# Earlier routing ranks, repacked first-pass token transposes and a narrower first wait in the expert passes

A Trainium2 kernel in raw Bass, reviewed for correctness before it was run.

## The reference

~~~python
import math
import jax, jax.numpy as jnp
from jax import lax
import numpy as np
D_MODEL = 1024
BATCH = 1
SEQ = 1024
DEPTH = 1
CHUNK = 64
D_MIX = D_MODEL
D_CONV = D_MIX // 2
CONV_GROUPS = 8
CONV_WIDTH = 31
HEAD_DIM = 64
N_HEADS = (D_MIX - D_CONV) // HEAD_DIM
N_KV = 2
GROUP = N_HEADS // N_KV
WINDOW = 128
WINDOW_CHUNKS = WINDOW // CHUNK
IN_COLS = 2 * D_CONV + N_HEADS * HEAD_DIM + 2 * N_KV * HEAD_DIM
N_EXPERTS = 32
TOP_K = 4
D_FF = D_MODEL
SWIGLU_LIMIT = 7.0
SWIGLU_ALPHA = 1.702
EXPERT_BLOCK = 128
EPS = 1e-5
kernel_name = "hybrid_conformer_swa_sink_moe_block"
def rms_norm(x, g):
    xf = x.astype(jnp.float32)
    y = xf * lax.rsqrt(jnp.mean(xf * xf, axis=-1, keepdims=True) + EPS)
    return (y * g.astype(jnp.float32)).astype(x.dtype)
def layer_norm(x, g, b):
    xf = x.astype(jnp.float32)
    mu = jnp.mean(xf, axis=-1, keepdims=True)
    var = jnp.mean(jnp.square(xf - mu), axis=-1, keepdims=True)
    y = (xf - mu) * lax.rsqrt(var + EPS)
    return (y * g.astype(jnp.float32) + b.astype(jnp.float32)).astype(x.dtype)
def conformer_conv_group(a, conv_w, conv_b, ln_g, ln_b):
    val, gate = a[..., :D_CONV], a[..., D_CONV:]
    z = val * jax.nn.sigmoid(gate)
    z = lax.conv_general_dilated(
        z, conv_w[:, None, :].astype(z.dtype), window_strides=(1,),
        padding=[(CONV_WIDTH - 1, 0)],
        dimension_numbers=("NWC", "WIO", "NWC"),
        feature_group_count=D_CONV) + conv_b
    z = layer_norm(z, ln_g, ln_b)
    return jax.nn.silu(z)
def swa_sink_attention(q, k, v, q_norm_g, k_norm_g, sinks):
    B, S, _ = q.shape
    NC = S // CHUNK
    q = rms_norm(q.reshape(B, S, N_HEADS, HEAD_DIM), q_norm_g)
    k = rms_norm(k.reshape(B, S, N_KV, HEAD_DIM), k_norm_g)
    q = q.reshape(B, NC, CHUNK, N_KV, GROUP, HEAD_DIM)
    k = k.reshape(B, NC, CHUNK, N_KV, HEAD_DIM)
    v = v.reshape(B, NC, CHUNK, N_KV, HEAD_DIM)
    def band(t):
        parts = []
        for j in range(WINDOW_CHUNKS - 1, -1, -1):
            shifted = jnp.concatenate([jnp.zeros_like(t[:, :j]), t[:, :NC - j]], axis=1) if j > 0 else t
            parts.append(shifted)
        return jnp.concatenate(parts, axis=2)
    kb, vb = band(k), band(v)
    scale = 1.0 / math.sqrt(HEAD_DIM)
    s = jnp.einsum("bnqhgd,bnkhd->bnhgqk", q, kb,
                   preferred_element_type=jnp.float32) * scale
    chunk_id = jnp.arange(NC)[:, None]
    key_chunk_offset = (WINDOW_CHUNKS - 1) - jnp.arange(WINDOW)[None, :] // CHUNK
    valid = chunk_id >= key_chunk_offset
    s = jnp.where(valid[None, :, None, None, None, :], s, jnp.finfo(jnp.float32).min)
    sink = sinks.astype(jnp.float32).reshape(N_KV, GROUP)[None, None, :, :, None, None]
    m = jnp.maximum(jnp.max(s, axis=-1, keepdims=True), sink)
    e = jnp.exp(s - m)
    p = e / (jnp.sum(e, axis=-1, keepdims=True) + jnp.exp(sink - m))
    o = jnp.einsum("bnhgqk,bnkhd->bnqhgd", p.astype(vb.dtype), vb)
    return o.reshape(B, S, N_HEADS * HEAD_DIM)
def clamped_swiglu_expert(xb, w1, b1, w2, b2):
    h = xb @ w1 + b1
    x_glu = jnp.minimum(h[..., :D_FF], SWIGLU_LIMIT)
    x_lin = jnp.clip(h[..., D_FF:], -SWIGLU_LIMIT, SWIGLU_LIMIT)
    act = x_glu * jax.nn.sigmoid(SWIGLU_ALPHA * x_glu) * (x_lin + 1.0)
    return act @ w2 + b2
def moe(xf, router_w, router_b, w1, b1, w2, b2):
    T, D = xf.shape
    logits = (xf @ router_w).astype(jnp.float32) + router_b.astype(jnp.float32)
    top_val, top_idx = lax.top_k(logits, TOP_K)
    gates = jax.nn.softmax(top_val, axis=-1)
    A = T * TOP_K
    e_flat = top_idx.reshape(A)
    order = jnp.argsort(e_flat, stable=True)
    e_sorted = e_flat[order]
    counts = jnp.bincount(e_flat, length=N_EXPERTS)
    start = jnp.cumsum(counts) - counts
    padded = (counts + EXPERT_BLOCK - 1) // EXPERT_BLOCK * EXPERT_BLOCK
    pad_end = jnp.cumsum(padded)
    pad_start = pad_end - padded
    dest_sorted = pad_start[e_sorted] + (jnp.arange(A) - start[e_sorted])
    n_blocks = -(-A // EXPERT_BLOCK) + N_EXPERTS
    P = n_blocks * EXPERT_BLOCK
    slot_token = jnp.zeros((P,), jnp.int32).at[dest_sorted].set((order // TOP_K).astype(jnp.int32))
    block_expert = jnp.minimum(
        jnp.searchsorted(pad_end, jnp.arange(n_blocks) * EXPERT_BLOCK, side="right"),
        N_EXPERTS - 1)
    def run_block(args):
        tok, e = args
        return clamped_swiglu_expert(xf[tok], w1[e], b1[e], w2[e], b2[e])
    ys = lax.map(run_block, (slot_token.reshape(n_blocks, EXPERT_BLOCK), block_expert))
    ys = ys.reshape(P, D)
    dest = jnp.zeros((A,), jnp.int32).at[order].set(dest_sorted.astype(jnp.int32))
    y_assign = ys[dest].reshape(T, TOP_K, D)
    return jnp.einsum("tk,tkd->td", gates.astype(y_assign.dtype), y_assign)
def setup_inputs(seed: int = 0) -> dict:
    key = jax.random.key(seed)
    ks = jax.random.split(key, 20)
    f32 = jnp.float32
    nrm = lambda k, shape, s: jax.random.normal(k, shape, f32) * s
    return {
        "x": nrm(ks[0], (BATCH, SEQ, D_MODEL), 1.0),
        "norm1_g": 1.0 + nrm(ks[1], (D_MODEL,), 0.02),
        "w_in": nrm(ks[2], (D_MODEL, IN_COLS), D_MODEL ** -0.5),
        "conv_w": nrm(ks[3], (CONV_WIDTH, D_CONV), CONV_WIDTH ** -0.5),
        "conv_b": nrm(ks[4], (D_CONV,), 0.02),
        "conv_ln_g": 1.0 + nrm(ks[5], (D_CONV,), 0.02),
        "conv_ln_b": nrm(ks[6], (D_CONV,), 0.02),
        "q_norm_g": 1.0 + nrm(ks[7], (HEAD_DIM,), 0.02),
        "k_norm_g": 1.0 + nrm(ks[8], (HEAD_DIM,), 0.02),
        "sinks": nrm(ks[9], (N_HEADS,), 1.0),
        "w_out": nrm(ks[10], (D_MIX, D_MODEL), D_MIX ** -0.5),
        "norm2_g": 1.0 + nrm(ks[11], (D_MODEL,), 0.02),
        "router_w": nrm(ks[12], (D_MODEL, N_EXPERTS), D_MODEL ** -0.5),
        "router_b": nrm(ks[13], (N_EXPERTS,), 0.01),
        "w1": nrm(ks[14], (N_EXPERTS, D_MODEL, 2 * D_FF), D_MODEL ** -0.5),
        "b1": nrm(ks[15], (N_EXPERTS, 2 * D_FF), 0.02),
        "w2": nrm(ks[16], (N_EXPERTS, D_FF, D_MODEL), D_FF ** -0.5),
        "b2": nrm(ks[17], (N_EXPERTS, D_MODEL), 0.02),
    }
def reference(x, norm1_g, w_in, conv_w, conv_b, conv_ln_g, conv_ln_b, q_norm_g,
              k_norm_g, sinks, w_out, norm2_g, router_w, router_b, w1, b1, w2, b2):
    B, S, D = x.shape
    h = x
    for _ in range(DEPTH):
        u = rms_norm(h, norm1_g)
        proj = u @ w_in
        c0 = 2 * D_CONV
        c1 = c0 + N_HEADS * HEAD_DIM
        c2 = c1 + N_KV * HEAD_DIM
        conv_out = conformer_conv_group(proj[..., :c0], conv_w, conv_b, conv_ln_g, conv_ln_b)
        attn_out = swa_sink_attention(proj[..., c0:c1], proj[..., c1:c2], proj[..., c2:],
                                      q_norm_g, k_norm_g, sinks)
        mixed = jnp.concatenate([conv_out, attn_out], axis=-1)
        h = h + mixed @ w_out
        v = rms_norm(h, norm2_g).reshape(B * S, D)
        h = h + moe(v, router_w, router_b, w1, b1, w2, b2).reshape(B, S, D)
    return h
_drawn_inputs = setup_inputs
def setup_inputs(seed=0):
    import zlib
    import numpy as np
    out = dict(_drawn_inputs(seed))
    spreads = {}
    factors = {'q_norm_g': 6.055, 'k_norm_g': 3.577, 'sinks': 4.121, 'b1': 5.498, 'b2': 6.289}
    for name, (base, spread) in spreads.items():
        noise = np.random.default_rng([zlib.crc32(name.encode()), seed]).standard_normal(out[name].shape)
        drawn = base * np.exp(spread * noise) if base else spread * noise
        out[name] = __import__('jax').numpy.asarray(drawn.astype(out[name].dtype))
    for name, factor in factors.items():
        out[name] = (out[name] * factor).astype(out[name].dtype)
    return out
~~~

## The kernel before

This version passed the check below.

Parts that the change does not touch are left out, as marked.

~~~python
from contextlib import ExitStack
import numpy as np
import concourse.bass as bass
from concourse import mybir
P = 128
SEQ, D = 1024, 1024
NT = SEQ // P
KD = D // P
D_CONV, WIDTH = 512, 31
CT = D_CONV // P
PAD = WIDTH - 1
HD, NH, NKV = 64, 8, 2
GROUP = NH // NKV
QKV = NH * HD + 2 * NKV * HD
CHUNK = 64
WIN = 3 * CHUNK
NE, TOPK, FF = 32, 4, 1024
MT = FF // P
SLOTS = 256
WIDTHS = [128, 136, 144, 152, 176, 192, 256]
QG_ROWS = 32
QUADS = (SLOTS - P) // QG_ROWS
TQ = 64
QMAX = NE + SEQ * TOPK // SLOTS
QROW = D // 4 + NE
ROW = 4 * QROW
LIMIT, ALPHA, EPS = 7.0, 1.702, 1e-5
NEG = -1.0e30
HALF = 512
BANK_PAIRS = ((0, 2), (1, 3))
def hybrid_block(nc, x, norm1_g, w_in, conv_w, conv_b, conv_ln_g, conv_ln_b, q_norm_g, k_norm_g, sinks,
                 w_out, norm2_g, router_w, router_b, w1, b1, w2, b2, out):
    f32, bf16, i32, u32 = mybir.dt.float32, mybir.dt.bfloat16, mybir.dt.int32, mybir.dt.uint32
    ALU, ACT, AX = mybir.AluOpType, mybir.ActivationFunctionType, mybir.AxisListType
# ... lines 35 to 37 left out
    rows_d = nc.dram_tensor("token_rows", [SEQ, ROW], f32, kind="Internal").ap()
    quads_d = rows_d.rearrange("s (q c) -> (s q) c", q=4)
    out_q = out2.rearrange("s (q c) -> (s q) c", q=4)
    with ExitStack() as ctx:
        ctx.enter_context(nc.allow_non_contiguous_dma(reason="small constants"))
        def sb(name, shape, dt=f32):
            return ctx.enter_context(nc.sbuf_tensor(name, shape, dt))
        def sem(name):
            return ctx.enter_context(nc.semaphore(name))
        KW = 256
# ... lines 48 to 77 left out
        S = part(9.5, NH, WIN)
# ... lines 79 to 132 left out
        top8 = sb("top8", [P, 8])
        ix8 = sb("ix8", [P, 8], u32)
        ixf = sb("ixf", [P, 8])
        mk = sb("mk", [P, 2, NE])
        eg = sb("eg", [P, NE])
        gg = sb("gg", [P, NE])
        gs = sb("gs", [P, 4])
        Mb = sb("Mb", [P, NT, NE], bf16)
        Mf = sb("Mf", [P, NT, NE])
        pos = sb("pos", [P, NT, NE])
        nE = sb("nE", [P, NE])
        rka = sb("rka", [P, NT, NE])
        rkd = sb("rkd", [P, NT, NE])
        rank = sb("rank", [P, NT, NE])
        cand = sb("cand", [P, 5, P])
        given = sb("given", [P, P])
        least = sb("least", [P, P])
        iota_c = sb("iota_c", [P, P])
        dead = sb("dead", [P, 1])
        wraps = sb("wraps", [P, 1])
        place = sb("place", [P, TQ])
# ... lines 154 to 182 left out
        bank = [ctx.enter_context(nc.psum_tensor(f"bank{b}", [P, HALF], f32)) for b in range(8)]
# ... lines 184 to 202 left out
        lvar, lrs, ln_mm, cn_done, mix_ready = (sem(n) for n in ("lvar", "lrs", "ln_mm", "cn_done", "mix_ready"))
        wo_mm, h_half, h_ready, h_sq, h_rs, v_ready = (sem(n) for n in (
            "wo_mm", "h_half", "h_ready", "h_sq", "h_rs", "v_ready"))
        vt_mm, vt_ev, lg_mm, lg_neg, eg_ready, gate_ready, mask_ready, lt_mm, lt_ev, fold_ready = (
            sem(n) for n in ("vt_mm", "vt_ev", "lg_mm", "lg_neg", "eg_ready", "gate_ready", "mask_ready", "lt_mm", "lt_ev",
                             "fold_ready"))
        y_ready = sem("y_ready")
        row_out = [sem(f"row_out{i}") for i in range(2)]
        h_out = [sem(f"h_out{i}") for i in range(4)]
        rank_mm, diag_ready, tab_mm, tab_ready = (sem(n) for n in ("rank_mm", "diag_ready", "tab_mm", "tab_ready"))
        w1_in = [sem(f"w1_in{c}") for c in range(2)]
        w2_in = [sem(f"w2_in{c}") for c in range(2)]
        oh_ready, idx_mm, idx_ready = sem("oh_ready"), sem("idx_mm"), sem("idx_ready")
        gath_in = [sem(f"gath_in{h}") for h in range(2)]
        first_tok_ready = sem("first_tok_ready")
        quad_in, g2_in, spots_ready, spread_mm, idx_q_ready = (sem(n) for n in (
            "quad_in", "g2_in", "spots_ready", "spread_mm", "idx_q_ready"))
        xt_mm, xt_ev, cur_ready = sem("xt_mm"), sem("xt_ev"), sem("cur_ready")
        hid_mm, hid_free, g1_ready, sg_ready, sg_free, act_ready = (sem(n) for n in (
# ... lines 222 to 226 left out
        N_ROWS, N_SMALL = 10, 4
        ATTN = range(NT)
        EARLY, UNITS = 2, 2 * CT
# ... lines 230 to 232 left out
        def store_rows(sp, t):
            sp.wait_ge(h_ready, t + 1)
            sp.dma_start(out2[t * P:(t + 1) * P, :], hb[:, t % 4, :]).then_inc(h_out[t % 4], 16)
            sp.wait_ge(gate_ready, t + 1)
            sp.dma_start(rows_d[t * P:(t + 1) * P, :], vrow[:, t % 2, :]).then_inc(row_out[t % 2], 16)
        def expert(w, e):
            return w[e] if isinstance(e, int) else w[ds(e, 1), :, :].rearrange("e a b -> (e a) b")
        def load_w1(sp, c, e):
            src = expert(w1, e)
            for side in range(2):
                lo = side * FF + c * HALF
                sp.dma_start(w1_sb[:, :, lo:lo + HALF],
                             src[:, lo:lo + HALF].rearrange("(k p) n -> p k n", p=P)).then_inc(w1_in[c], 16)
        def load_w2(sp, c, e):
            src = expert(w2, e)
            sp.dma_start(w2_sb[:, :, c * HALF:(c + 1) * HALF],
                         src[:, c * HALF:(c + 1) * HALF].rearrange("(k p) n -> p k n", p=P)).then_inc(w2_in[c], 16)
        def load_b2(sp, e):
            src = b2[e:e + 1, :] if isinstance(e, int) else b2[ds(e, 1), :]
            sp.dma_start(b2_rows, src.to_broadcast([P, D])).then_inc(b2_in, 16)
            for j in range(4):
                sp.dma_start(b2_q[j * QG_ROWS:(j + 1) * QG_ROWS, :],
                             src[:, j * (D // 4):(j + 1) * (D // 4)].to_broadcast([QG_ROWS, D // 4])).then_inc(b2_in, 16)
        @block.sync
        def _(sp):
            def rows(v, n):
                return v.rearrange("(r c) -> r c", r=n)
            def load_x(ts):
                for t in ts:
                    sp.dma_start(xin[:, t, :], x2[t * P:(t + 1) * P, :]).then_inc(x_in[t], 16)
            def load_cv(i, lo, n):
                for side in range(2):
                    at = side * D_CONV + lo
# ... lines 266 to 281 left out
            for dst, src in as_rows:
                sp.dma_start(dst, src).then_inc(rows_in, 16)
            load_x(range(4, NT))
            for dst, src in small:
                sp.dma_start(dst, src).then_inc(small_in, 16)
            load_cv(1, P, D_CONV - P)
            sp.dma_start(w_qkv, w_in[:, 2 * D_CONV:].rearrange("(k p) n -> p k n", p=P)).then_inc(wqkv_in, 16)
            sp.wait_ge(val_mm, UNITS - EARLY)
            sp.dma_start(w_o[:, 0:CT, :], w_out[0:D_CONV, :].rearrange("(k p) n -> p k n", p=P)).then_inc(wo_in, 16)
            for g in range(NKV):
                lo = D_CONV + g * GROUP * HD
                sp.dma_start(w_o[g * HD:(g + 1) * HD, CT:KD, :],
                             w_out[lo:lo + GROUP * HD, :].rearrange("(j p) n -> p j n", p=HD)).then_inc(wo_in, 16)
            sp.wait_ge(conv_done, 2)
            sp.dma_start(g2_row, norm2_g.rearrange("(o n) -> o n", o=1).to_broadcast([P, D])).then_inc(g2_in, 16)
            for t in range(NT):
                if t >= 2:
                    sp.wait_ge(h_ready, t - 1)
                sp.dma_start(xh[:, t % 2, :], x2[t * P:(t + 1) * P, :]).then_inc(xh_in[t % 2], 16)
                if t == 3:
# ... lines 302 to 363 left out
        def _(pool):
            own = [0]
            def link(ins):
                own[0] += 1
                ins.then_inc(pool_own, 1)
                pool.wait_ge(pool_own, own[0])
            def rsqrt_mean(dst, src, n, done):
                w = src.shape[-1]
                link(pool.tensor_scalar(src, src, 1.0 / n, EPS, ALU.mult, ALU.add))
                pool.tensor_tensor(dst, src, mhalf[:, 0:w], ALU.pow).then_inc(done, 1)
            link(pool.memset(ident[:], 0.0))
            link(pool.affine_select(out=ident[:], in_=ident[:], compare_op=ALU.not_equal, fill=1.0, base=0,
# ... lines 376 to 426 left out
            for t in range(NT):
                pool.wait_ge(h_sq, t + 1)
                rsqrt_mean(rs[:, 2, t:t + 1], ss[:, 2, t:t + 1], D, h_rs)
            for i in range(2):
                pool.wait_ge(row_out[i], 16 * (NT // 2))
            gather_first(pool)
            for i in range(4):
                pool.wait_ge(h_out[i], 16 * (NT // 4))
            link(pool.memset(zeros, 0.0))
            for i, landed in enumerate((added, quad_added)):
# ... lines 437 to 442 left out
            def landed(pool, q):
                pool.wait_ge(added, q * 16 + 16)
                pool.wait_ge(quad_added, pool.snap(wide, min_val=0, max_val=QMAX) * (16 * QUADS) + 16)
            with pool.Fori(0, n_pass) as q:
                over = pool.value_load(tabI[0:1, ds(q + TQ, 1)])
# ... lines 448 to 463 left out
        def act_pass(a, q):
            q8 = a.snap(q * 8)
            q2 = a.snap(q * 2)
            for m in range(MT):
                a.wait_ge(g1_ready, q8 + m + 1)
                a.wait_ge(sg_free, q8 + m + 1)
                a.activation(sg[:, m % 2, :], g1[:, m % 2, :], ACT.Sigmoid, scale=ALPHA).then_inc(sg_ready, 1)
            def take_rows(b):
                a.wait_ge(yt_mm, q2 + b + 1)
                if b == 0:
                    a.wait_ge(cur_ready, q + 1)
                    a.wait_ge(all_landed, q + 1)
                lo = b * HALF
                a.activation(ytok[:, lo:lo + HALF], bank[4 + b][:], ACT.Copy, scale=gate_cur[:, 0:1]).then_inc(yt_ev, 1)
            def take_quads():
                a.wait_ge(yq_mm, q + 1)
# ... lines 480 to 487 left out
        def _(a):
# ... lines 489 to 517 left out
            def take_val(i, src):
                a.activation(valb[:, i % 2, :], src[:], ACT.Copy).then_inc(glu_ev, 1)
            def tap_zero(i):
                c, h = divmod(i, 2)
# ... lines 522 to 534 left out
            def take_kv(s):
# ... lines 536 to 539 left out
                a.activation(sq[:, HALF:HALF + P], bank[5][:, 0:P], ACT.Square)
                a.activation(vv[:, s, :], bank[5][:, P:2 * P], ACT.Copy).then_inc(kv_ev, 1)
            def take_qT(s):
                a.wait_ge(qt_mm, s + 1)
# ... lines 544 to 574 left out
            def take_PT(s):
                for g in range(NKV):
                    a.wait_ge(pt_mm, 3 * s + g + 1)
                    a.activation(PTc[:, g * GROUP:(g + 1) * GROUP, :],
                                 bank[g][:].rearrange("p (j q) -> p j q", j=GROUP), ACT.Copy).then_inc(pt_ev, 1)
                a.wait_ge(pt_mm, 3 * s + 3)
                a.activation(PTp, bank[older_bank(s)][:].rearrange("p (j q) -> p j q", j=NH), ACT.Copy
# ... lines 582 to 632 left out
            def h_square(t):
                a.wait_ge(h_ready, t + 1)
                if t >= 1:
                    a.wait_ge(h_sq, t)
                a.activation(hsq, hb[:, t % 4, :], ACT.Square, accum_out=ss[:, 2, t:t + 1]
                             ).then_inc(h_sq, 1)
            def take_vT(t, sides=(0, 1)):
                if t >= 1:
                    a.wait_ge(lt_mm, t)
                for b in sides:
                    a.wait_ge(vt_mm, 2 * t + b + 1)
                    a.activation(vT[:, 4 * b:4 * b + 4, :], bank[4 + b][:].rearrange("p (k q) -> p k q", k=4),
                                 ACT.Copy).then_inc(vt_ev, 1)
            def take_lT(t):
                a.wait_ge(lt_mm, t + 1)
                a.activation(lgT[:], bank[6][:, 0:P], ACT.Copy).then_inc(lt_ev, 1)
            def gate_exp(t):
                a.wait_ge(lg_neg, t + 1)
# ... lines 651 to 661 left out
                    take_PT(NT - 1)
                    swish(1)
                if 1 <= t < NT - 1:
                    gate_exp(t - 1)
            take_vT(NT - 1, (0,))
            gate_exp(NT - 2)
            h_square(NT - 1)
            take_lT(NT - 1)
            gate_exp(NT - 1)
            a.wait_ge(h_sq, NT)
            for h in range(2):
                a.wait_ge(gath_in[h], 16)
                a.activation(first_tok[:, h, :].rearrange("p (k q r) -> p q k r", k=KD, q=4),
                             gath[:, h, :].rearrange("p (q c) -> p q c", q=4)[:, :, 0:D // 4]
                             .rearrange("p q (k r) -> p q k r", k=KD), ACT.Copy
                             ).then_inc(first_tok_ready, 1)
            for i in range(2):
                a.wait_ge(h_out[i], 16 * (NT // 4))
            for i in range(4):
                a.wait_ge(xt_mm, i + 1)
                for k in (2 * i, 2 * i + 1):
                    last = a.activation(xT[:, k, :], bank[6 + i % 2][:, (k % 2) * SLOTS:(k % 2 + 1) * SLOTS], ACT.Copy)
                last.then_inc(xt_ev, 1)
            a.sem_inc(yq_ev, 1)
            a.wait_ge(tab_ready, 1)
            n_pass = a.value_load(tabI[0:1, 3 * TQ:3 * TQ + 1], min_val=NE, max_val=QMAX)
            with a.Fori(0, n_pass) as q:
                act_pass(a, q)
        OWN = 32
        FIRST_Q = SLOTS + 8
        def take_codes(v):
            return v.tensor_copy(idf[:], bank[2][:, SLOTS:SLOTS + 4])
        def take_idx(v, dst):
            codes = idf[:].rearrange("p (h c) -> p c h", c=2)
            return v.scalar_tensor_tensor(dst, codes[:, 0], float(P), codes[:, 1], ALU.mult, ALU.add)
        def dve_pass(v, q, e, e_next, prep, one_hots):
# ... lines 698 to 705 left out
            def hidden_a(m):
                r = m % 2
                if m >= 2:
                    v.wait_ge(act_ready, q8 + (m - 1))
                v.wait_ge(hid_mm, q8 + m + 1)
                v.tensor_scalar(g1[:, r, :], bank[r][:, 0:SLOTS], b1c[:, m:m + 1], LIMIT, ALU.add, ALU.min
                                ).then_inc(g1_ready, 1)
                v.tensor_scalar(l1[:, r, :], bank[r][:, SLOTS:], b1c[:, MT + m:MT + m + 1], LIMIT + 1.0,
                                ALU.add, ALU.min).then_inc(hid_free, 1)
            def hidden_b(m):
                r = m % 2
                v.wait_ge(sg_ready, q8 + m + 1)
                own[0] += 1
                v.tensor_tensor(tt[:, r, :], g1[:, r, :], sg[:, r, :], ALU.mult).then_inc(dve_loop, 1)
# ... lines 720 to 726 left out
            for m in range(1, MT):
# ... lines 728 to 732 left out
                if m == 2:
# ... lines 734 to 739 left out
                    v.tensor_tensor(spots[:], idxf[:].unsqueeze(2).to_broadcast([P, 2, 4]),
                                    quad[:].unsqueeze(1).to_broadcast([P, 2, 4]), ALU.mult).then_inc(spots_ready, 1)
                if m == 3:
                    v.wait_ge(spread_mm, q + 2)
                    v.tensor_scalar(idx_q[:], bank[6][:, 16:24], 4.0, quad_id[:], ALU.mult, ALU.add
                                    ).then_inc(idx_q_ready, 1)
                if m == 4:
                    v.wait_ge(all_landed, q + 1)
                    v.tensor_copy(idx_cur[:], idx_pass[:, 0:1])
                    v.tensor_copy(idxq_cur[:], idxq_pass[:])
                    v.tensor_copy(gq_cur[:], gq_pass[:])
                    link(v.tensor_copy(gate_cur[:], gate_pass[:]))
                    v.sem_inc(cur_ready, 1)
            hidden_b(MT - 1)
            v.wait_ge(quad_in, q * 128 + 128)
            for g in range(8):
                ins = v.transpose(xT[:, :, g * 32:(g + 1) * 32], gath_q[:, g, 0:D // 4].rearrange("p (k r) -> p k r", k=KD))
                if g % 2 == 1:
                    ins.then_inc(xt_ev, 1)
            next_gates = gath_q[:, :, ds(e_next + D // 4, 1)].rearrange("p g o -> p (g o)")
            v.tensor_copy(gq_pass[:], next_gates[:, QUADS:])
            link(v.tensor_tensor(gsel[:], next_gates[:, 0:QUADS], quad[:], ALU.mult))
            link(v.tensor_reduce(gate_pass[:], gsel[:], AX.X, ALU.add))
            v.sem_inc(dve_loop, OWN - own[0])
            v.wait_ge(b2_in, q * 80 + 80)
# ... lines 765 to 775 left out
        def _(v):
# ... lines 777 to 806 left out
            v.tensor_copy(cols[:, KD:30], bank[3][:, KD:30])
            v.tensor_copy(cols[:, CW:CW + CT * WIDTH], bank[3][:, CW:CW + CT * WIDTH]).then_inc(cols_done, 1)
            for g in range(KD + 1, 2 * KD, 2):
                take_uT(g)
            v.wait_ge(consts, 1)
            v.wait_ge(fold_ready, 1)
            link(v.tensor_tensor(lg[:], fold[:], iota_e[:], ALU.mult))
            link(v.tensor_reduce(tc[:, 0:1], lg[:], AX.X, ALU.add))
            link(v.tensor_scalar(tc[:, 1:2], qcol[:], tc[:, 0:1], float(SLOTS // NE), ALU.subtract, ALU.mult))
            v.wait_ge(small_in, 16 * N_SMALL)
            v.wait_ge(cols_done, 1)
            for k in range(KD):
                v.tensor_scalar(rw[:, k, :], rw[:, k, :], col(G2 + k), None, ALU.mult)
            v.wait_ge(b1_mm, 1)
            link(v.tensor_copy(b1T[:], bank[2][:]))
            b1v = b1T[:].rearrange("p (e s) -> p e s", e=NE)
            v.tensor_scalar_add(b1v[:, :, MT:], b1v[:, :, MT:], 1.0).then_inc(b1_done, 1)
            SPLIT = 16
            taps = [(0, 0, 1, j) for j in range(1, 1 + SPLIT)]
            taps += [(0, 0, 2, j) for j in range(1 + SPLIT, WIDTH)]
            taps += [(0, 1, 2, j) for j in range(1, 1 + SPLIT)]
            for c in range(1, CT):
                for h in range(2):
                    taps += [(c, h, h + 1, j) for j in range(1, WIDTH)]
            def tap(c, lo, hi, j):
                v.wait_ge(first_tap, 2 * c + hi)
                lo, n = lo * HALF, (hi - lo) * HALF
                out_ = cT[:, c, lo:lo + n]
# ... lines 835 to 843 left out
            def norm_qk(s, blocks):
# ... lines 845 to 855 left out
                v.tensor_tensor(qn[:, GROUP], qs[:, HALF:HALF + P].rearrange("p (g d) -> p g d", g=NKV),
                                r[:, NH:10].unsqueeze(2).to_broadcast([P, NKV, HD]), ALU.mult).then_inc(qn_ready, 1)
            def softmax_a(s):
                v.wait_ge(s_ev, 4 * s + 4)
                link(v.tensor_reduce(mx[:], S, AX.X, ALU.max))
                link(v.tensor_tensor(mx[:], mx[:], sink[:], ALU.max))
                v.tensor_scalar_mul(nmx[:], mx[:], -1.0)
                v.tensor_tensor(sd[:], sink[:], mx[:], ALU.subtract).then_inc(m_ready, 1)
            def softmax_b(s):
                v.wait_ge(e_ready, s + 1)
                link(v.tensor_tensor(den[:], den[:], es[:], ALU.add))
                v.reciprocal(rden[:], den[:]).then_inc(rden_ready, 1)
            def center(h):
                v.wait_ge(mean_mm, h + 1)
                for c in range(CT):
                    t_ = cT[:, c, h * HALF:(h + 1) * HALF]
                    v.tensor_tensor(t_, t_, bank[5][:], ALU.subtract).then_inc(cen_done, 1)
            def deviation(h):
                v.wait_ge(var_mm, h + 1)
# ... lines 875 to 910 left out
            def residual(t, sides=(0, 1)):
                v.wait_ge(xh_in[t % 2], 16 * (t // 2 + 1))
                if t >= 4:
                    v.wait_ge(h_out[t % 4], 16 * (t // 4))
                for b in sides:
                    v.wait_ge(wo_mm, 2 * t + b + 1)
                    v.tensor_tensor(hb[:, t % 4, b * HALF:(b + 1) * HALF], bank[mixed_bank(t) + b][:],
                                    xh[:, t % 2, b * HALF:(b + 1) * HALF], ALU.add).then_inc(h_ready if b else h_half, 1)
            def norm_v(t):
                v.wait_ge(h_rs, t + 1)
# ... lines 921 to 930 left out
            def route(t):
# ... lines 932 to 939 left out
                for k in range(1, TOPK):
                    dst = Mf[:, t, :] if k == TOPK - 1 else mk[:, k % 2, :]
                    link(v.scalar_tensor_tensor(dst, iota_e[:], ixf[:, k:k + 1], mk[:, (k - 1) % 2, :],
                                                ALU.is_equal, ALU.add))
                v.tensor_copy(Mb[:, t, :], Mf[:, t, :]).then_inc(mask_ready, 1)
                v.wait_ge(eg_ready, t + 1)
                link(v.tensor_tensor(gg[:], eg[:], Mf[:, t, :], ALU.mult))
                link(v.tensor_reduce(gs[:, 1:2], gg[:], AX.X, ALU.add))
                link(v.reciprocal(gs[:, 2:3], gs[:, 1:2]))
                v.tensor_scalar(vrow[:, t % 2, :].rearrange("p (q c) -> p q c", q=4)[:, :, D // 4:],
                                gg[:].unsqueeze(1).to_broadcast([P, 4, NE]), gs[:, 2:3], None, ALU.mult).then_inc(gate_ready, 1)
            for t in range(NT - 1):
                residual(t)
                if t == 0:
                    softmax_b(NT - 1)
                    deviation(1)
                    rescale(1)
                norm_v(t)
                if t >= 1:
                    route(t - 1)
            residual(NT - 1, (0,))
            route(NT - 2)
            residual(NT - 1, (1,))
            v.wait_ge(lt_mm, NT - 1)
            v.wait_ge(vt_mm, 2 * NT)
            v.tensor_copy(vT[:, 4:8, :], bank[5][:].rearrange("p (k q) -> p k q", k=4)).then_inc(vt_ev, 1)
            norm_v(NT - 1)
            route(NT - 1)
            v.wait_ge(rank_mm, 1)
            pos_mm = bank[0][:, 0:NT * NE].rearrange("p (t e) -> p t e", e=NE)
            link(v.tensor_copy(nE[:], bank[0][:, NT * NE:NT * NE + NE]))
            link(v.scalar_tensor_tensor(rka[:, :, 0], tokid[:], nE[:, 0:1], pos_mm[:, :, 0], ALU.add, ALU.subtract))
            link(v.tensor_tensor(rkd[:, :, 0], pos_mm[:, :, 0], rka[:, :, 0], ALU.subtract))
            link(v.tensor_tensor(rkd[:, :, 0], rkd[:, :, 0], Mf[:, :, 0], ALU.mult))
            link(v.tensor_tensor(r8[:], rka[:, :, 0], rkd[:, :, 0], ALU.add))
            def prep(ranks, base):
                return v.tensor_scalar(r8[:], ranks, base, None, ALU.subtract)
            def one_hots():
                for t in range(NT):
                    last = v.tensor_scalar(onehot[:, t, :], iota_s[:], r8[:, t:t + 1], None, ALU.is_equal)
                last.then_inc(oh_ready, 1)
            one_hots()
            v.tensor_copy(pos[:], pos_mm)
            v.wait_ge(idx_mm, 1)
            link(take_codes(v))
            take_idx(v, idx_next[:]).then_inc(idx_ready, 1)
            take_idx(v, idxf[:])
            ROUNDS = P // NE
            left, tier, circ, keys, hits = (cand[:, i, :] for i in range(5))
            EXPERT, BASE, OWN_KEY, OWN_CIRC, AT, RUN, WRAP, TIER, PACK = range(9)
            def t1(c):
                return tc[:, c:c + 1]
# ... lines 992 to 1016 left out
            for i, c in enumerate((EXPERT, TIER, PACK, BASE)):
                last = v.tensor_scalar(diag[:, i * TQ:(i + 1) * TQ], place[:], t1(c), None, ALU.mult)
            last.then_inc(diag_ready, 1)
            v.wait_ge(tab_mm, 1)
            v.tensor_copy(tabI[:, 0:3 * TQ], bank[1][:, 0:3 * TQ])
            v.tensor_copy(baseB[:], bank[1][:, 3 * TQ:4 * TQ])
            v.tensor_scalar(tabI[:, 3 * TQ + 1:3 * TQ + 2], wraps[:], 0.0, 1.0, ALU.is_gt, ALU.add)
            v.tensor_scalar(tabI[:, 3 * TQ:3 * TQ + 1], dead[:], -1.0, float(P), ALU.mult, ALU.add).then_inc(tab_ready, 1)
            for h in range(2):
                v.wait_ge(gath_in[h], 16)
            v.tensor_copy(gate_pass[:], gath[:, 0, D // 4:D // 4 + 1])
            v.tensor_scalar(spots[:, 0, :], quad[:], idxf[:, 1:2], None, ALU.mult)
            v.tensor_scalar(spots[:, 1, :], quad[:], gath[:, 1, D // 4:D // 4 + 1], None, ALU.mult).then_inc(spots_ready, 1)
            v.sem_inc(hid_free, 2)
            v.sem_inc(sg_free, 2)
            link(v.tensor_tensor(rka[:], tokid[:].unsqueeze(2).to_broadcast([P, NT, NE]), pos[:], ALU.subtract))
            link(v.tensor_tensor(rka[:], rka[:], nE[:].unsqueeze(1).to_broadcast([P, NT, NE]), ALU.add))
            link(v.tensor_tensor(rkd[:], pos[:], rka[:], ALU.subtract))
            link(v.tensor_tensor(rkd[:], rkd[:], Mf[:], ALU.mult))
            link(v.tensor_tensor(rank[:], rka[:], rkd[:], ALU.add))
            v.wait_ge(spread_mm, 1)
            v.tensor_scalar(idx_q[:, QUADS:], bank[2][:, FIRST_Q:FIRST_Q + QUADS], 4.0, quad_id[:], ALU.mult, ALU.add)
            link(v.tensor_copy(gq_pass[:], bank[2][:, FIRST_Q + QUADS:FIRST_Q + 2 * QUADS]))
            for i in range(4):
                v.wait_ge(h_out[i], 16 * (NT // 4))
            v.wait_ge(tab_ready, 1)
            n_pass = v.value_load(tabI[0:1, 3 * TQ:3 * TQ + 1], min_val=NE, max_val=QMAX)
            with v.Fori(0, n_pass) as q:
                e = v.value_load(tabI[0:1, ds(q, 1)])
                e_next = v.value_load(tabI[0:1, ds(q + 1, 1)])
                dve_pass(v, q, e, e_next, prep, one_hots)
        def pe_pass(pe, q, n, halves, slots_to_tokens):
            mm = pe.matmul
            q2, q4, q8 = pe.snap(q * 2), pe.snap(q * 4 + 4), pe.snap(q * 8)
            q16, q32 = pe.snap(q * 16 + 16), pe.snap(q * 32 + 32)
            for m in range(MT):
                if m % 4 == 0:
                    pe.wait_ge(w1_in[m // 4], q32)
                pe.wait_ge(hid_free, q8 + m + 1)
                for side in range(2):
                    lo = side * FF + m * P
                    for k in range(KD):
                        if m == 0 and side == 0 and k == 0:
                            pe.wait_ge(xt_ev, q4)
                        last = mm(bank[m % 2][:, side * SLOTS:side * SLOTS + n],
                                  w1_sb[:, k, lo:lo + P], xT[:, k, 0:n],
                                  start=k == 0, stop=k == KD - 1)
                last.then_inc(hid_mm, 1)
                if m == 1:
                    slots_to_tokens(q + 2, halves)
                if m == 3:
                    pe.wait_ge(spots_ready, q + 2)
                    mm(bank[6][:, 16:24], copies[:], spots[:].rearrange("p h g -> p (h g)"), start=True,
                       stop=True).then_inc(spread_mm, 1)
            def down_rows(b):
                pe.wait_ge(w2_in[b], q16)
                pe.wait_ge(yt_ev, q2)
                for m in range(MT):
                    if b == 0:
                        pe.wait_ge(act_ready, q8 + m + 1)
                    last = mm(bank[4 + b][:], act[:, m, 0:P], w2_sb[:, m, b * HALF:(b + 1) * HALF],
                              start=m == 0, stop=m == MT - 1)
# ... lines 1079 to 1097 left out
        def _(pe):
            mm = pe.matmul
            pe.wait_ge(ident_ready, 1)
            pe.wait_ge(g1_in, 16)
            pe.transpose(bank[7][:, 0:KD], rows30[0:KD, :], ident[0:KD, 0:KD]).then_inc(g1_mm, 1)
            def trans_first():
                for t in range(4):
# ... lines 1105 to 1124 left out
            def trans_u(groups):
                for g in groups:
                    h, k = divmod(g, KD)
                    if k == 0:
                        pe.wait_ge(u_ready, 4 * (h + 1))
                    pe.wait_ge(ut_act if g % 2 == 0 else ut_dve, g // 2 - 1)
                    for t in range(4):
                        last = pe.transpose(turned_bank(g)[:, t * P:(t + 1) * P], xin[:, 4 * h + t, k * P:(k + 1) * P],
                                            ident[:])
                    last.then_inc(ut_mm, 1)
            def gated(i, side, dst, ks=range(KD), turned=None):
                c, h = divmod(i, 2)
                lo = side * D_CONV + c * P
                for k in ks:
                    if turned is not None:
                        pe.wait_ge(ut_act if k % 2 == 0 else ut_dve, turned * (KD // 2) + k // 2 + 1)
                    last = mm(dst[:], w_cv[:, k, lo:lo + P], uT[:, k, h * HALF:(h + 1) * HALF],
                              start=k == 0, stop=k == KD - 1)
# ... lines 1143 to 1184 left out
            def trans_q(s):
# ... lines 1186 to 1191 left out
                if s >= 1 and unit_of(s - 1) is not None:
                    pe.wait_ge(glu_ev, 2 * unit_of(s - 1) + 2)
                pe.transpose(bank[7][:, 0:P], flat[:, GROUP, :], ident[:]).then_inc(qt_mm, 1)
            def scores(s):
                pe.wait_ge(qt_ev, s + 1)
# ... lines 1197 to 1236 left out
            def out_half(t, part_, sides=(0, 1), ins=range(CT)):
                if part_ == 0 and 0 in ins:
# ... lines 1239 to 1248 left out
                    if t >= 3:
                        pe.wait_ge(h_ready, t - 1)
                for b in sides:
                    for i in ins:
# ... lines 1253 to 1256 left out
                    if part_ == 1 and CT - 1 in ins:
                        last.then_inc(wo_mm, 1)
            def mean_sum(h, lo, hi):
                if lo == 0:
                    pe.wait_ge(kv_ev, NT)
                    pe.wait_ge(consts, 1)
                    if h == 1:
                        pe.wait_ge(cen_done, CT)
                pe.wait_ge(conv_done, 2 if h == 1 and hi == CT else 1)
                for c in range(lo, hi):
                    last = mm(bank[5][:], ones_ln[:], cT[:, c, h * HALF:(h + 1) * HALF], start=c == 0, stop=c == CT - 1)
# ... lines 1268 to 1321 left out
                scores(s)
            mean_sum(1, CT - 1, CT)
            pe.wait_ge(fold_ready, 1)
            def keep_busy(n):
                for _ in range(n):
                    mm(bank[3][:, 0:SLOTS], ident[:], b1T[:, 0:SLOTS], start=True, stop=True)
            def fold_logits(u):
                pe.wait_ge(lt_ev, u + 1)
                mm(bank[6][:, P:P + NE], lgT[:], fold[:], start=True, stop=True).then_inc(lg_mm, 1)
            def turn_rows(u, sides=(0, 1)):
                if u == 0:
                    pe.wait_ge(cn_done, 2 * CT)
                if u == 1:
                    pe.wait_ge(o_ev, NT)
                for b in sides:
                    if u >= 1:
                        pe.wait_ge(vt_ev, 2 * u)
                    if u == 0 and b == 1:
                        pe.wait_ge(pt_ev, 3 * NT)
                    pe.wait_ge(h_ready if b else h_half, u + 1)
                    for k in range(4):
                        c = 4 * b + k
                        last = pe.transpose(bank[4 + b][:, k * P:(k + 1) * P], hb[:, u % 4, c * P:(c + 1) * P], ident[:])
                    last.then_inc(vt_mm, 1)
            def logits(u):
                pe.wait_ge(vt_ev, 2 * u + 2)
                if u >= 1:
                    pe.wait_ge(lg_neg, u)
# ... lines 1350 to 1380 left out
            turn_rows(NT - 2)
            fold_logits(NT - 3)
            out_half(NT - 1, 1, (0,))
            logits(NT - 2)
            out_half(NT - 1, 1, (1,), range(2))
            turn_rows(NT - 1, (0,))
            fold_logits(NT - 2)
            out_half(NT - 1, 1, (1,), range(2, CT))
            turn_rows(NT - 1, (1,))
            keep_busy(1)
            logits(NT - 1)
            keep_busy(1)
            fold_logits(NT - 1)
            def rank_terms(t, us):
                for u in us:
                    pe.wait_ge(mask_ready, u + 1)
                    last = mm(bank[0][:, t * NE:(t + 1) * NE], tri_b[:] if u == t else ones_b[:], Mb[:, u, :],
                              start=u == 0, stop=u == min(t, NT - 1))
                return last
            pe.wait_ge(h_ready, NT)
            for t in range(NT - 1):
                rank_terms(t, range(t + 1))
            keep_busy(4)
            rank_terms(NT, range(NT))
            rank_terms(NT - 1, range(NT)).then_inc(rank_mm, 1)
            keep_busy(6)
            def slots_to_tokens(n, halves=2):
                pe.wait_ge(oh_ready, n)
                for h in range(halves):
                    for t in range(NT):
                        last = mm(bank[2][:, SLOTS + 2 * h:SLOTS + 2 * h + 2], onehot[:, t, h * P:(h + 1) * P], tokcode[:, t, :],
                                  start=t == 0, stop=t == NT - 1)
                last.then_inc(idx_mm, 1)
            slots_to_tokens(1)
            keep_busy(11)
            def first_x(i, h):
                if i >= 2 and h == 0:
                    pe.wait_ge(xt_ev, i - 1)
                for k in (2 * i, 2 * i + 1):
                    at = (k % 2) * SLOTS + h * P
                    last = pe.transpose(bank[6 + i % 2][:, at:at + P], first_tok[:, h, k * P:(k + 1) * P], ident[:])
                if h == 1:
                    last.then_inc(xt_mm, 1)
            for h in range(2):
                pe.wait_ge(first_tok_ready, h + 1)
                for i in range(2):
                    first_x(i, h)
                if h == 0:
                    keep_busy(3)
                    pe.wait_ge(diag_ready, 1)
                    mm(bank[1][:, 0:4 * TQ], ones_f[:], diag[:], start=True, stop=True).then_inc(tab_mm, 1)
            for h in range(2):
                first_x(2, h)
            pe.wait_ge(tab_ready, 1)
            n_laps = pe.value_load(tabI[0:1, 3 * TQ + 1:3 * TQ + 2], min_val=1, max_val=2)
            for h in range(2):
                first_x(3, h)
            pe.wait_ge(spots_ready, 1)
            mm(bank[2][:, FIRST_Q:FIRST_Q + 2 * QUADS], copies[:], spots[:].rearrange("p h g -> p (h g)"), start=True,
               stop=True).then_inc(spread_mm, 1)
            done = pe.alloc_register("passes_done")
            pe.reg_mov(done, 0)
            with pe.Fori(0, n_laps) as lap:
                lap_base = pe.snap(lap * (len(WIDTHS) * P))
                def passes(begin, end, n, halves):
                    with pe.Fori(begin, end):
# ... lines 1447 to 1461 left out
_INS = ["x", "norm1_g", "w_in", "conv_w", "conv_b", "conv_ln_g", "conv_ln_b", "q_norm_g", "k_norm_g", "sinks",
        "w_out", "norm2_g", "router_w", "router_b", "w1", "b1", "w2", "b2"]
def kernel(**inputs):
# ... lines 1465 to 1468 left out
    for name in _INS:
        a = np.ascontiguousarray(inputs[name])
        arrays[f"in_{name}"] = a
        args.append(nc.dram_tensor(f"in_{name}", a.shape, mybir.dt.from_np(a.dtype), kind="ExternalInput").ap())
    out = nc.dram_tensor("out", (1, SEQ, D), mybir.dt.float32, kind="ExternalOutput").ap()
# ... lines 1474 to 1477 left out
~~~

## The change

The change shortens the gap between routing and the first expert pass. Unrouted tokens now take ranks down from 1023, so `rank` is a matmul count plus a term each `route(t)` can prepare, and half of expert 0's one-hots are built before the last token tile is routed. The first gathered tokens are transposed one half at a time into two full banks per half. Passes of width 128 wait only for the low half of `xT`.

~~~diff
--- before.py
+++ after.py
@@ -138,11 +138,10 @@
         gg = sb("gg", [P, NE])
         gs = sb("gs", [P, 4])
         Mb = sb("Mb", [P, NT, NE], bf16)
         Mf = sb("Mf", [P, NT, NE])
-        pos = sb("pos", [P, NT, NE])
         nE = sb("nE", [P, NE])
-        rka = sb("rka", [P, NT, NE])
+        rtok = sb("rtok", [P, NT])
         rkd = sb("rkd", [P, NT, NE])
         rank = sb("rank", [P, NT, NE])
         cand = sb("cand", [P, 5, P])
         given = sb("given", [P, P])
@@ -208,8 +207,9 @@
                              "fold_ready"))
         y_ready = sem("y_ready")
         row_out = [sem(f"row_out{i}") for i in range(2)]
         h_out = [sem(f"h_out{i}") for i in range(4)]
+        early_mm = sem("early_mm")
         rank_mm, diag_ready, tab_mm, tab_ready = (sem(n) for n in ("rank_mm", "diag_ready", "tab_mm", "tab_ready"))
         w1_in = [sem(f"w1_in{c}") for c in range(2)]
         w2_in = [sem(f"w2_in{c}") for c in range(2)]
         oh_ready, idx_mm, idx_ready = sem("oh_ready"), sem("idx_mm"), sem("idx_ready")
@@ -667,22 +667,20 @@
             gate_exp(NT - 2)
             h_square(NT - 1)
             take_lT(NT - 1)
             gate_exp(NT - 1)
-            a.wait_ge(h_sq, NT)
+            for i in range(2):
+                a.wait_ge(h_out[i], 16 * (NT // 4))
             for h in range(2):
                 a.wait_ge(gath_in[h], 16)
-                a.activation(first_tok[:, h, :].rearrange("p (k q r) -> p q k r", k=KD, q=4),
-                             gath[:, h, :].rearrange("p (q c) -> p q c", q=4)[:, :, 0:D // 4]
-                             .rearrange("p q (k r) -> p q k r", k=KD), ACT.Copy
-                             ).then_inc(first_tok_ready, 1)
-            for i in range(2):
-                a.wait_ge(h_out[i], 16 * (NT // 4))
-            for i in range(4):
-                a.wait_ge(xt_mm, i + 1)
-                for k in (2 * i, 2 * i + 1):
-                    last = a.activation(xT[:, k, :], bank[6 + i % 2][:, (k % 2) * SLOTS:(k % 2 + 1) * SLOTS], ACT.Copy)
-                last.then_inc(xt_ev, 1)
+                for b in range(2):
+                    a.activation(first_tok[:, h, b * HALF:(b + 1) * HALF].rearrange("p (k q r) -> p q k r", k=4, q=4),
+                                 gath[:, h, :].rearrange("p (q c) -> p q c", q=4)[:, :, b * P:(b + 1) * P]
+                                 .rearrange("p q (k r) -> p q k r", k=4), ACT.Copy).then_inc(first_tok_ready, 1)
+                for b in range(2):
+                    a.wait_ge(xt_mm, 2 * h + b + 1)
+                    a.activation(xT[:, 4 * b:4 * b + 4, h * P:(h + 1) * P],
+                                 bank[6 - 2 * h + b][:].rearrange("p (k s) -> p k s", k=4), ACT.Copy).then_inc(xt_ev, 1)
             a.sem_inc(yq_ev, 1)
             a.wait_ge(tab_ready, 1)
             n_pass = a.value_load(tabI[0:1, 3 * TQ:3 * TQ + 1], min_val=NE, max_val=QMAX)
             with a.Fori(0, n_pass) as q:
@@ -751,8 +749,9 @@
                     link(v.tensor_copy(gate_cur[:], gate_pass[:]))
                     v.sem_inc(cur_ready, 1)
             hidden_b(MT - 1)
             v.wait_ge(quad_in, q * 128 + 128)
+            v.wait_ge(xt_ev, q * 4 + 4)
             for g in range(8):
                 ins = v.transpose(xT[:, :, g * 32:(g + 1) * 32], gath_q[:, g, 0:D // 4].rearrange("p (k r) -> p k r", k=KD))
                 if g % 2 == 1:
                     ins.then_inc(xt_ev, 1)
@@ -812,8 +811,9 @@
             v.wait_ge(fold_ready, 1)
             link(v.tensor_tensor(lg[:], fold[:], iota_e[:], ALU.mult))
             link(v.tensor_reduce(tc[:, 0:1], lg[:], AX.X, ALU.add))
             link(v.tensor_scalar(tc[:, 1:2], qcol[:], tc[:, 0:1], float(SLOTS // NE), ALU.subtract, ALU.mult))
+            v.tensor_scalar(rtok[:], tokid[:], float(SEQ - 1), None, ALU.subtract)
             v.wait_ge(small_in, 16 * N_SMALL)
             v.wait_ge(cols_done, 1)
             for k in range(KD):
                 v.tensor_scalar(rw[:, k, :], rw[:, k, :], col(G2 + k), None, ALU.mult)
@@ -947,8 +947,16 @@
                 link(v.tensor_reduce(gs[:, 1:2], gg[:], AX.X, ALU.add))
                 link(v.reciprocal(gs[:, 2:3], gs[:, 1:2]))
                 v.tensor_scalar(vrow[:, t % 2, :].rearrange("p (q c) -> p q c", q=4)[:, :, D // 4:],
                                 gg[:].unsqueeze(1).to_broadcast([P, 4, NE]), gs[:, 2:3], None, ALU.mult).then_inc(gate_ready, 1)
+                link(v.tensor_scalar(rkd[:, t, :], Mf[:, t, :], 1.0, rtok[:, t:t + 1], ALU.subtract, ALU.mult))
+            pos_mm = bank[0][:, 0:NT * NE].rearrange("p (t e) -> p t e", e=NE)
+            def first_ranks(lo, hi):
+                link(v.tensor_tensor(r8[:, lo:hi], pos_mm[:, lo:hi, 0], rkd[:, lo:hi, 0], ALU.add))
+            def first_one_hots(lo, hi):
+                for t in range(lo, hi):
+                    last = v.tensor_scalar(onehot[:, t, :], iota_s[:], r8[:, t:t + 1], None, ALU.is_equal)
+                return last
             for t in range(NT - 1):
                 residual(t)
                 if t == 0:
                     softmax_b(NT - 1)
@@ -962,25 +970,26 @@
             residual(NT - 1, (1,))
             v.wait_ge(lt_mm, NT - 1)
             v.wait_ge(vt_mm, 2 * NT)
             v.tensor_copy(vT[:, 4:8, :], bank[5][:].rearrange("p (k q) -> p k q", k=4)).then_inc(vt_ev, 1)
+            v.wait_ge(early_mm, 1)
+            first_ranks(0, NT - 1)
+            first_one_hots(0, 4)
             norm_v(NT - 1)
             route(NT - 1)
+            first_one_hots(4, NT - 1)
             v.wait_ge(rank_mm, 1)
-            pos_mm = bank[0][:, 0:NT * NE].rearrange("p (t e) -> p t e", e=NE)
-            link(v.tensor_copy(nE[:], bank[0][:, NT * NE:NT * NE + NE]))
-            link(v.scalar_tensor_tensor(rka[:, :, 0], tokid[:], nE[:, 0:1], pos_mm[:, :, 0], ALU.add, ALU.subtract))
-            link(v.tensor_tensor(rkd[:, :, 0], pos_mm[:, :, 0], rka[:, :, 0], ALU.subtract))
-            link(v.tensor_tensor(rkd[:, :, 0], rkd[:, :, 0], Mf[:, :, 0], ALU.mult))
-            link(v.tensor_tensor(r8[:], rka[:, :, 0], rkd[:, :, 0], ALU.add))
+            first_ranks(NT - 1, NT)
+            first_one_hots(NT - 1, NT).then_inc(oh_ready, 1)
             def prep(ranks, base):
                 return v.tensor_scalar(r8[:], ranks, base, None, ALU.subtract)
             def one_hots():
                 for t in range(NT):
                     last = v.tensor_scalar(onehot[:, t, :], iota_s[:], r8[:, t:t + 1], None, ALU.is_equal)
                 last.then_inc(oh_ready, 1)
-            one_hots()
-            v.tensor_copy(pos[:], pos_mm)
+            v.wait_ge(rank_mm, 2)
+            link(v.tensor_copy(nE[:], bank[1][:, NT * NE:NT * NE + NE]))
+            v.tensor_tensor(rank[:], pos_mm, rkd[:], ALU.add)
             v.wait_ge(idx_mm, 1)
             link(take_codes(v))
             take_idx(v, idx_next[:]).then_inc(idx_ready, 1)
             take_idx(v, idxf[:])
@@ -1028,16 +1037,8 @@
             v.tensor_scalar(spots[:, 0, :], quad[:], idxf[:, 1:2], None, ALU.mult)
             v.tensor_scalar(spots[:, 1, :], quad[:], gath[:, 1, D // 4:D // 4 + 1], None, ALU.mult).then_inc(spots_ready, 1)
             v.sem_inc(hid_free, 2)
             v.sem_inc(sg_free, 2)
-            link(v.tensor_tensor(rka[:], tokid[:].unsqueeze(2).to_broadcast([P, NT, NE]), pos[:], ALU.subtract))
-            link(v.tensor_tensor(rka[:], rka[:], nE[:].unsqueeze(1).to_broadcast([P, NT, NE]), ALU.add))
-            link(v.tensor_tensor(rkd[:], pos[:], rka[:], ALU.subtract))
-            link(v.tensor_tensor(rkd[:], rkd[:], Mf[:], ALU.mult))
-            link(v.tensor_tensor(rank[:], rka[:], rkd[:], ALU.add))
-            v.wait_ge(spread_mm, 1)
-            v.tensor_scalar(idx_q[:, QUADS:], bank[2][:, FIRST_Q:FIRST_Q + QUADS], 4.0, quad_id[:], ALU.mult, ALU.add)
-            link(v.tensor_copy(gq_pass[:], bank[2][:, FIRST_Q + QUADS:FIRST_Q + 2 * QUADS]))
             for i in range(4):
                 v.wait_ge(h_out[i], 16 * (NT // 4))
             v.wait_ge(tab_ready, 1)
             n_pass = v.value_load(tabI[0:1, 3 * TQ:3 * TQ + 1], min_val=NE, max_val=QMAX)
@@ -1046,9 +1047,10 @@
                 e_next = v.value_load(tabI[0:1, ds(q + 1, 1)])
                 dve_pass(v, q, e, e_next, prep, one_hots)
         def pe_pass(pe, q, n, halves, slots_to_tokens):
             mm = pe.matmul
-            q2, q4, q8 = pe.snap(q * 2), pe.snap(q * 4 + 4), pe.snap(q * 8)
+            q2, q8 = pe.snap(q * 2), pe.snap(q * 8)
+            q4, q4_low = pe.snap(q * 4 + 4), pe.snap(q * 4 + 2)
             q16, q32 = pe.snap(q * 16 + 16), pe.snap(q * 32 + 32)
             for m in range(MT):
                 if m % 4 == 0:
                     pe.wait_ge(w1_in[m // 4], q32)
@@ -1056,9 +1058,9 @@
                 for side in range(2):
                     lo = side * FF + m * P
                     for k in range(KD):
                         if m == 0 and side == 0 and k == 0:
-                            pe.wait_ge(xt_ev, q4)
+                            pe.wait_ge(xt_ev, q4 if n > P else q4_low)
                         last = mm(bank[m % 2][:, side * SLOTS:side * SLOTS + n],
                                   w1_sb[:, k, lo:lo + P], xT[:, k, 0:n],
                                   start=k == 0, stop=k == KD - 1)
                 last.then_inc(hid_mm, 1)
@@ -1327,8 +1329,14 @@
                     mm(bank[3][:, 0:SLOTS], ident[:], b1T[:, 0:SLOTS], start=True, stop=True)
             def fold_logits(u):
                 pe.wait_ge(lt_ev, u + 1)
                 mm(bank[6][:, P:P + NE], lgT[:], fold[:], start=True, stop=True).then_inc(lg_mm, 1)
+            def rank_terms(t, us, dst=bank[0]):
+                for u in us:
+                    pe.wait_ge(mask_ready, u + 1)
+                    last = mm(dst[:, t * NE:(t + 1) * NE], tri_b[:] if u == t else ones_b[:], Mb[:, u, :],
+                              start=u == 0, stop=u == min(t, NT - 1))
+                return last
             def turn_rows(u, sides=(0, 1)):
                 if u == 0:
                     pe.wait_ge(cn_done, 2 * CT)
                 if u == 1:
@@ -1386,25 +1394,20 @@
             turn_rows(NT - 1, (0,))
             fold_logits(NT - 2)
             out_half(NT - 1, 1, (1,), range(2, CT))
             turn_rows(NT - 1, (1,))
-            keep_busy(1)
+            pe.wait_ge(h_ready, NT)
+            for t in range(NT - 1):
+                last = rank_terms(t, range(t + 1))
+            last.then_inc(early_mm, 1)
             logits(NT - 1)
             keep_busy(1)
             fold_logits(NT - 1)
-            def rank_terms(t, us):
-                for u in us:
-                    pe.wait_ge(mask_ready, u + 1)
-                    last = mm(bank[0][:, t * NE:(t + 1) * NE], tri_b[:] if u == t else ones_b[:], Mb[:, u, :],
-                              start=u == 0, stop=u == min(t, NT - 1))
-                return last
-            pe.wait_ge(h_ready, NT)
-            for t in range(NT - 1):
-                rank_terms(t, range(t + 1))
-            keep_busy(4)
-            rank_terms(NT, range(NT))
+            keep_busy(3)
+            pe.wait_ge(mask_ready, NT)
             rank_terms(NT - 1, range(NT)).then_inc(rank_mm, 1)
-            keep_busy(6)
+            rank_terms(NT, range(NT), bank[1]).then_inc(rank_mm, 1)
+            keep_busy(2)
             def slots_to_tokens(n, halves=2):
                 pe.wait_ge(oh_ready, n)
                 for h in range(halves):
                     for t in range(NT):
@@ -1412,30 +1415,26 @@
                                   start=t == 0, stop=t == NT - 1)
                 last.then_inc(idx_mm, 1)
             slots_to_tokens(1)
             keep_busy(11)
-            def first_x(i, h):
-                if i >= 2 and h == 0:
-                    pe.wait_ge(xt_ev, i - 1)
-                for k in (2 * i, 2 * i + 1):
-                    at = (k % 2) * SLOTS + h * P
-                    last = pe.transpose(bank[6 + i % 2][:, at:at + P], first_tok[:, h, k * P:(k + 1) * P], ident[:])
+            def first_x(h):
                 if h == 1:
-                    last.then_inc(xt_mm, 1)
-            for h in range(2):
-                pe.wait_ge(first_tok_ready, h + 1)
-                for i in range(2):
-                    first_x(i, h)
-                if h == 0:
-                    keep_busy(3)
-                    pe.wait_ge(diag_ready, 1)
-                    mm(bank[1][:, 0:4 * TQ], ones_f[:], diag[:], start=True, stop=True).then_inc(tab_mm, 1)
-            for h in range(2):
-                first_x(2, h)
+                    pe.wait_ge(vt_ev, 2 * NT)
+                for k in range(KD):
+                    if k % 4 == 0:
+                        pe.wait_ge(first_tok_ready, 2 * h + k // 4 + 1)
+                    last = pe.transpose(bank[6 - 2 * h + k // 4][:, (k % 4) * P:(k % 4 + 1) * P],
+                                        first_tok[:, h, k * P:(k + 1) * P], ident[:])
+                    if k % 4 == 3:
+                        last.then_inc(xt_mm, 1)
+            first_x(0)
+            keep_busy(1)
+            pe.wait_ge(diag_ready, 1)
+            mm(bank[1][:, 0:4 * TQ], ones_f[:], diag[:], start=True, stop=True).then_inc(tab_mm, 1)
+            keep_busy(1)
+            first_x(1)
             pe.wait_ge(tab_ready, 1)
             n_laps = pe.value_load(tabI[0:1, 3 * TQ + 1:3 * TQ + 2], min_val=1, max_val=2)
-            for h in range(2):
-                first_x(3, h)
             pe.wait_ge(spots_ready, 1)
             mm(bank[2][:, FIRST_Q:FIRST_Q + 2 * QUADS], copies[:], spots[:].rearrange("p h g -> p (h g)"), start=True,
                stop=True).then_inc(spread_mm, 1)
             done = pe.alloc_register("passes_done")
~~~

## The check

The check is the build for the chip, then a run in the instruction-level simulator with its race detector on. The run must end, and the outputs must be finite and agree with the reference within bounds. The ways it can end:

A. it passes
B. a data race: two accesses to the same memory (SBUF, PSUM or DRAM) that nothing orders, a PSUM bank conflict among them
C. a semaphore race: a wait that different increments can meet, or an increment or clear that is not ordered with a wait and can change what the wait sees
D. deadlock or hang: instructions wait on each other for ever, whether the build finds the cycle, the simulator stops, or the run times out
E. NaN or inf turns up in an output or on the way
F. wrong values: finite, but they differ from the reference by more than the check allows
G. a read of memory that was never written or still holds another tile's data, or an access out of bounds
H. the build refuses the kernel: no space, an operand or instruction that the hardware rules do not allow, or a check of the builder such as low-precision accumulation
I. the chip stops the program with an error

## The review, before the run

**Rank formula: safe.** `rkd = (Mf-1)*(tokid-1023)` is 0 for a routed token and `1023-tokid` otherwise. An unrouted rank is 1023 minus the number of unrouted tokens before it, so these fill 1023 down to nE. The result is still a permutation and exact in fp32. `Mf` is linked before `rkd` reads it, and many later links separate `rtok` from its first use.

**Banks 0 and 1: safe.** `pe.wait_ge(h_ready, NT)` still precedes the rank matmuls. DVE reads bank 0 after `early_mm`. PE writes bank 0 again only after `pe.wait_ge(mask_ready, NT)`, which `route(NT-1)` raises after the linked `first_ranks(0, NT-1)`. The totals go to bank 1 columns 256..287, and DVE copies them after `rank_mm` reaches 2. `tab_mm` writes bank 1 only after `diag_ready`.

**Deadlock around `early_mm`: none found.** It needs masks 1..7, and `route(NT-2)` precedes the last residual. `logits(NT-1)` needs `vt_ev`, which DVE raises before it waits for `early_mm`.

**First transposes: safe.** `first_tok_ready` counts 1..4 against waits of `2*h + k//4 + 1`. `xt_mm` counts 1..4 against `2*h + b + 1`. Half 0 uses banks 6 and 7, half 1 uses 4 and 5 behind `pe.wait_ge(vt_ev, 2 * NT)`. The copy indices match: 4 x 4 x 32 elements per half row. Down-projection writes to bank 4 wait for `act_ready`, which follows ACT's evacuations. The dropped `h_sq` wait is implied by `gath_in`, because the pool waits for every `h_sq` before it gathers.

**`xt_ev`: safe.** ACT gives 4, then DVE gives 4 per pass. `q*4+2` covers columns 0..127 in pass 0 (both `b` copies of half 0) and later (g=0..3). The new `v.wait_ge(xt_ev, q * 4 + 4)` keeps DVE's increments and writes behind ACT's.

**Less certain.** `onehot` is written earlier than before, and its placement is not shown. `rtok` reads `tokid` after only `consts` and `fold_ready`, and the write of `tokid` is not shown either.

**Least trust: the deleted tail before the DVE loop.** The old rank block ended with three lines unrelated to ranks:
- `v.wait_ge(spread_mm, 1)`
- `v.tensor_scalar(idx_q[:, QUADS:], bank[2][:, FIRST_Q:FIRST_Q + QUADS], ...)`
- `link(v.tensor_copy(gq_pass[:], bank[2][:, FIRST_Q + QUADS:...]))`

They are removed, and no added line writes `gq_pass` or `idx_q`. PE still computes the values into bank 2 and raises `spread_mm`, but nothing reads them.

Trip q=0: the writes of these buffers visible in the pass are `idx_q` at m == 3 and `gq_pass` after `hidden_b(MT - 1)`. Both carry the next pass's values. At m == 4 of pass 0, `v.tensor_copy(gq_cur[:], gq_pass[:])` reads a buffer with no visible earlier write. The simulator holds NaN there, so `gq_cur` becomes NaN.

`take_quads` belongs to ACT's pass and waits only for `yq_mm` at q+1, so it appears to run on every pass and to scale the quad rows by `gq_cur`. Those products would be NaN whatever expert 0's width. If expert 0 has more than 128 tokens, they are also scattered into the output. The matching indices in `idxq_pass` probably come from the unwritten half of `idx_q`, so they would be garbage too.

Only a hidden initialisation would save this, and the old code had no need for one. If NaN were checked only in the output and expert 0 were narrow, the run could survive. The missing write is a read of unwritten memory, and NaN is its likely first symptom.

Chances: A 8%, B 6%, C 2%, D 3%, E 46%, F 4%, G 28%, H 2%, I 1%.

Forecast: E

## The result

The version read memory that it had not written, or went out of bounds.

~~~text
RuntimeError: Attempt to read data for sbuf tensor idx_q (id: 73) accessed memory that's uninitialized
~~~

## The repair

A later version passed the same check. Against the failing version:

~~~diff
--- before.py
+++ after.py
@@ -1032,18 +1032,21 @@
             v.tensor_scalar(tabI[:, 3 * TQ + 1:3 * TQ + 2], wraps[:], 0.0, 1.0, ALU.is_gt, ALU.add)
             v.tensor_scalar(tabI[:, 3 * TQ:3 * TQ + 1], dead[:], -1.0, float(P), ALU.mult, ALU.add).then_inc(tab_ready, 1)
             for h in range(2):
                 v.wait_ge(gath_in[h], 16)
             v.tensor_copy(gate_pass[:], gath[:, 0, D // 4:D // 4 + 1])
             v.tensor_scalar(spots[:, 0, :], quad[:], idxf[:, 1:2], None, ALU.mult)
             v.tensor_scalar(spots[:, 1, :], quad[:], gath[:, 1, D // 4:D // 4 + 1], None, ALU.mult).then_inc(spots_ready, 1)
             v.sem_inc(hid_free, 2)
             v.sem_inc(sg_free, 2)
+            v.wait_ge(spread_mm, 1)
+            v.tensor_scalar(idx_q[:, QUADS:], bank[2][:, FIRST_Q:FIRST_Q + QUADS], 4.0, quad_id[:], ALU.mult, ALU.add)
+            link(v.tensor_copy(gq_pass[:], bank[2][:, FIRST_Q + QUADS:FIRST_Q + 2 * QUADS]))
             for i in range(4):
                 v.wait_ge(h_out[i], 16 * (NT // 4))
             v.wait_ge(tab_ready, 1)
             n_pass = v.value_load(tabI[0:1, 3 * TQ:3 * TQ + 1], min_val=NE, max_val=QMAX)
             with v.Fori(0, n_pass) as q:
                 e = v.value_load(tabI[0:1, ds(q, 1)])
                 e_next = v.value_load(tabI[0:1, ds(q + 1, 1)])
                 dve_pass(v, q, e, e_next, prep, one_hots)
         def pe_pass(pe, q, n, halves, slots_to_tokens):
~~~

## Why

**The fault.** The change deleted the old five-line rank computation before the DVE loop, and the three lines below it went with it:

- `v.wait_ge(spread_mm, 1)`
- `v.tensor_scalar(idx_q[:, QUADS:], bank[2][:, FIRST_Q:FIRST_Q + QUADS], 4.0, quad_id[:], ALU.mult, ALU.add)`
- `link(v.tensor_copy(gq_pass[:], bank[2][:, FIRST_Q + QUADS:FIRST_Q + 2 * QUADS]))`

These lines do not compute ranks. They give the first pass its second-half row indices and gates. The new code still builds `rank` elsewhere, from `pos_mm` and `rkd`, but no added line replaces these two writes.

**How the message comes about.** `QUADS` is (256 - 128) / 32 = 4 and `FIRST_Q` is 264. Before the loop PE still multiplies `copies` by `spots` into columns 264 to 271 of bank 2 and raises `spread_mm` to 1. Columns 264 to 267 were meant for `idx_q` and 268 to 271 for `gq_pass`. In the failing version no printed line reads them.

The only other write of `idx_q` printed above is in `dve_pass`, at m == 3. It waits `v.wait_ge(spread_mm, q + 2)`, which is 2 on trip q = 0, and it stores the next pass's indices. Any read of `idx_q` earlier than that on trip 0, or before the loop, finds bytes that no printed line wrote. The simulator stopped at such a read: "sbuf tensor idx_q (id: 73) accessed memory that's uninitialized".

The reading instruction is in lines left out. The likely one fills `idxq_pass`, which `v.tensor_copy(idxq_cur[:], idxq_pass[:])` consumes at m == 4. For pass 0 it must take its values before m == 3 overwrites `idx_q`.

`gq_pass` has the same defect. Its other printed write comes after `hidden_b(MT - 1)`, while `v.tensor_copy(gq_cur[:], gq_pass[:])` reads it at m == 4 of trip 0. The run ended before any message about it.

**The repair.** All three added lines restore what was deleted, and they differ in role.

- The `tensor_scalar` makes the reported read valid by storing columns 4 to 7 of `idx_q`. Columns 0 to 3 still have no printed write before m == 3, so, unless a line left out writes them, the repaired run, which passed, cannot have read them earlier.
- The `tensor_copy` into `gq_pass` supplies the first pass's gates. The message does not name it, but the code needs it.
- `v.wait_ge(spread_mm, 1)` orders both reads of bank 2 after PE's matmul. It makes no cycle: earlier in DVE's order come the increments of `tab_ready` and `spots_ready` that PE needs before that matmul.

This cures the fault, because it writes the computed indices and gates and not a filler value.

**What has nothing to do with it.** The repair leaves the new rank formula, `early_mm`, the totals in bank 1, the repacked transposes, and the `xt_ev` waits as they were, and that version passed. Deleting the rank arithmetic itself was also harmless.

**Not settled.** The evidence does not show which engine and instruction made the read, or whether the missing `gq_pass` write alone would have stopped the run first. No run of a version with only one of the two writes restored is shown.

## On a chip

Judging from the code, it would do harm on a chip: with no write, the first pass would take leftover SBUF bytes as the row indices and gates of its second 128 slots, so rows could be scaled wrongly or sent to wrong addresses. What those bytes would hold, and whether the pass would show it when expert 0 has at most 128 tokens, is not shown; nothing was run on a chip.

## The review in hindsight

The review named the cause but chose another letter. It listed the three deleted lines, noted that "no added line writes `gq_pass` or `idx_q`", and saw that the writes inside the pass carry the next pass's values. Comparing each deleted write with its remaining writers decided that.

The step that went wrong is the last: "The missing write is a read of unwritten memory, and NaN is its likely first symptom." It assumed that the simulator would let the read through and object only to the value, and it followed `gq_pass` at m == 4 as the leading case.

Its own remark that the indices "probably come from the unwritten half of `idx_q`" pointed to an earlier event. Pass 0's indices must be taken before the m == 3 line overwrites `idx_q`, so that read precedes the `gq_pass` copy at m == 4. Its own label for the defect, a read of unwritten memory, was letter G, which it gave 28% against 46% for E.

Its two open doubts, the earlier write of `onehot` and the early read of `tokid`, were closed, as far as this check can tell, by the repaired run, which kept both and passed.

## What to carry to other kernels

When a change deletes a block, list every buffer that the block wrote, and for each one find a remaining write that comes before its first read on trip 0. A write inside the loop that prepares the next pass does not serve the first. A matmul whose result no one reads any more can be a sign that a consumer was deleted by mistake. When the defect is a missing first write, the simulator may stop at the read itself, before any NaN is reported, as it did here.
